# A change to a kernel

A Trainium2 kernel in raw Bass. Each change is traced through the code before it is run; then its result is given, and at the end why.

## The inputs

From the reference program:

~~~python
D_MODEL = 1024
BATCH = 1
SEQ = 256
DEPTH = 1
CHUNK = 64
Q_BLOCK = 2 * CHUNK
SB_HEADS = 8
SB_HEAD_DIM = 64
SB_WIDTH = SB_HEADS * SB_HEAD_DIM
SSM_GROUP = 16
SSM_WIDTH = 512
SSM_GROUPS = SSM_WIDTH // SSM_GROUP
SSM_STATE = 64
PLE_DIM = 256
N_EXPERTS = 32
TOP_K = 4
D_FF = D_MODEL
SWIGLU_LIMIT = 7.0
SWIGLU_ALPHA = 1.702
MOE_BLOCK = 256
EPS = 1e-6
IN_COLS = 3 * SB_WIDTH + SSM_WIDTH + 2 * D_MODEL
kernel_name = "hybrid_stickbreak_s5_moe_ple"
_drawn_inputs = setup_inputs
def setup_inputs(seed: int = 0) -> dict:
    key = jax.random.key(seed)
    ks = iter(jax.random.split(key, 40))
    f32 = jnp.float32
    L = DEPTH
    def nrm(shape, scale):
        return jax.random.normal(next(ks), shape, f32) * scale
    def gain(shape):
        return 1.0 + 0.05 * jax.random.normal(next(ks), shape, f32)
    n_idx = jnp.arange(SSM_STATE, dtype=f32)
    return {
        "x": nrm((BATCH, SEQ, D_MODEL), 1.0),
        "p": nrm((DEPTH, BATCH, SEQ, PLE_DIM), 1.0),
        "g_mix": gain((L, D_MODEL)),
        "w_in": nrm((L, D_MODEL, IN_COLS), D_MODEL ** -0.5),
        "g_q": gain((L, SB_HEAD_DIM)),
        "g_k": gain((L, SB_HEAD_DIM)),
        "w_attn_branch": nrm((L, SB_WIDTH, D_MODEL), SB_WIDTH ** -0.5),
        "a_re": -0.5 + nrm((L, SSM_GROUPS, SSM_STATE), 0.01),
        "a_im": math.pi * n_idx + nrm((L, SSM_GROUPS, SSM_STATE), 0.01),
        "log_dt": jax.random.uniform(next(ks), (L, SSM_GROUPS), f32,
                                     math.log(1e-3), math.log(1e-1)),
        "b_re": nrm((L, SSM_GROUPS, SSM_STATE, SSM_GROUP), (2 * SSM_GROUP) ** -0.5),
        "b_im": nrm((L, SSM_GROUPS, SSM_STATE, SSM_GROUP), (2 * SSM_GROUP) ** -0.5),
        "c_re": nrm((L, SSM_GROUPS, SSM_GROUP, SSM_STATE), (2 * SSM_STATE) ** -0.5),
        "c_im": nrm((L, SSM_GROUPS, SSM_GROUP, SSM_STATE), (2 * SSM_STATE) ** -0.5),
        "d_skip": gain((L, SSM_WIDTH)),
        "w_glu": nrm((L, SSM_WIDTH, 2 * D_MODEL), SSM_WIDTH ** -0.5),
        "b_glu": nrm((L, 2 * D_MODEL), 0.01),
        "w_out": nrm((L, D_MODEL, D_MODEL), D_MODEL ** -0.5),
        "g_ffn": gain((L, D_MODEL)),
        "w_router": nrm((L, D_MODEL, N_EXPERTS), D_MODEL ** -0.5),
        "b_router": nrm((L, N_EXPERTS), 0.01),
        "w_up": nrm((L, N_EXPERTS, D_MODEL, 2 * D_FF), D_MODEL ** -0.5),
        "b_up": nrm((L, N_EXPERTS, 2 * D_FF), 0.01),
        "w_down": nrm((L, N_EXPERTS, D_FF, D_MODEL), D_FF ** -0.5),
        "b_down": nrm((L, N_EXPERTS, D_MODEL), 0.01),
        "g_ple_gate": gain((L, D_MODEL)),
        "w_ple_gate": nrm((L, D_MODEL, D_MODEL), D_MODEL ** -0.5),
        "w_ple_proj": nrm((L, PLE_DIM, D_MODEL), PLE_DIM ** -0.5),
        "g_ple_post": gain((L, D_MODEL)),
    }
def setup_inputs(seed=0):
    import zlib
    import numpy as np
    out = dict(_drawn_inputs(seed))
    spreads = {}
    factors = {'g_q': 2.717,
     'g_k': 3.195,
     'a_re': 8.0,
     'b_re': 3.043,
     'b_im': 3.704,
     'b_glu': 5.382,
     'b_up': 8.0,
     'b_down': 8.0,
     'g_ple_gate': 6.874}
    for name, (base, spread) in spreads.items():
        noise = np.random.default_rng([zlib.crc32(name.encode()), seed]).standard_normal(out[name].shape)
        drawn = base * np.exp(spread * noise) if base else spread * noise
        out[name] = __import__('jax').numpy.asarray(drawn.astype(out[name].dtype))
    for name, factor in factors.items():
        out[name] = (out[name] * factor).astype(out[name].dtype)
    return out
~~~

## The kernel

This version passes the check below. Parts that the changes do not touch are left out, as marked.

~~~python
from contextlib import ExitStack
import concourse.bass as bass
from concourse import mybir
P = 128
HALF = P // 2
BANK = 512
NBANKS = 8
F32 = mybir.dt.float32
BF16 = mybir.dt.bfloat16
I32 = mybir.dt.int32
ALU = mybir.AluOpType
ACT = mybir.ActivationFunctionType
# ... lines 13 to 51 left out
def hybrid_layer(nc, x, p, g_mix, w_in, g_q, g_k, w_attn, a_re, a_im, log_dt, b_re, b_im, c_re, c_im, d_skip,
                 w_glu, b_glu, w_out, g_ffn, w_router, b_router, w_up, b_up, w_down, b_down,
                 g_ple_gate, w_ple_gate, w_ple_proj, g_ple_post, out):
    _, SEQ, D = x.shape
# ... lines 56 to 61 left out
    DH = g_q.shape[1]
# ... lines 63 to 70 left out
    with ExitStack() as ctx:
        def sem(name):
            return ctx.enter_context(nc.semaphore(name))
        def sb(name, cols, dt=F32):
# ... lines 75 to 88 left out
        bank = [ctx.enter_context(nc.psum_tensor(f"bank{i}", [P, BANK], F32)) for i in range(NBANKS)]
# ... lines 90 to 107 left out
        QT = area(A_QT, PAIRS, SEQ)
        KT = area(A_KT, PAIRS, SEQ)
# ... lines 110 to 176 left out
        P_DSKIP, P_BGLU, P_GQ, P_GK = 0, 4, 20, 21
# ... lines 178 to 180 left out
        GPLE = small[:, 538:538 + DT]
        SSQ = small[:, 112:120]
        RSTD = small[:, 120:128]
# ... lines 184 to 205 left out
        names = ("x_in_0 x_in_1 half_in gain_mix_in params_in later_in dt_in bc_in ident_set odd_set b_zero x_sq x_ms x_root x_normal dt_rows angle_set "
# ... lines 207 to 211 left out
                 "pt_full pt_set pp_full pp_set gt_full gt_set bias_full bias_add head_read early_half late_0 late_1 late_2 xt3_late xt3_again xt3_again_set gate_set gw_sum gm_sum gp_full gp_read pg_sum x3_set x3_sq x3_ms x3_root xt3_full xt3_set pg_full "
                 "pg_sig fin_set stored dve_step act_step pool_step").split()
        S = {n: sem(n) for n in names}
# ... lines 215 to 227 left out
        READ = {c: sem(f"read{c}") for c in (0, 1, 2, 4)} | {3: M["up_u"], 5: M["y_full"]}
# ... lines 229 to 252 left out
        OVER = [spot(E - 1, c) for c in range(PER_EXPERT)]
        GSIG = place(OVER[3])[:, 0:TB * D].rearrange("p (t d) -> p t d", t=TB)
        X3_SQ = place(OVER[3])[:, TB * D:2 * TB * D].rearrange("p (t d) -> p t d", t=TB)
        GW_SUM = [place(OVER[i // 2])[:, 2048 * (i % 2):2048 * (i % 2 + 1)].rearrange("p (k n) -> p k n", k=4) for i in range(4)]
        GM_SUM = [place(OVER[2])[:, 512 * i:512 * (i + 1)].rearrange("p (k n) -> p k n", k=4) for i in range(4)]
        KEPT = [place(OVER[2])[:, 512 * i:512 * (i + 1)] for i in range(4, 8)]
        def gate_rows(half, t):
            return XT3[:, 4 * half:4 * (half + 1), P * t:P * (t + 1)]
# ... lines 261 to 264 left out
        def expert_source(e, c, n=1):
            one = slice(e, e + 1) if isinstance(e, int) else bass.ds(e, 1)
# ... lines 267 to 285 left out
        def turn_tables(eng, st, lo, n, tmp_at):
            def tt(*a):
                return st.link(eng.tensor_tensor(*a))
            tiles = slice(lo, lo + n)
# ... lines 290 to 311 left out
        GX, UG, UU, WTB, ATB, YB = 0, 1, 2, 3, 4, 5
        SCATTER = (6, 7, WTB, ATB)
        SCATTER_LAST = (UU, WTB, ATB, YB)
        XT3B = (GX, 6, 7, UG)
        EMBED = (6, 7, YB, WTB)
        BIAS = (GX, ATB, 6, 7)
        PARTS = [(0, slice(0, 512), GX), (0, slice(512, D), 6), (1, slice(0, 512), 7), (1, slice(512, 768), UG),
                 (1, slice(768, D), UU)]
        FIRST_PARTS = [(0, slice(0, 512)), (0, slice(512, D)), (1, slice(512, D)), (1, slice(0, 256)), (1, slice(256, 512))]
# ... lines 321 to 331 left out
        def _(sp):
# ... lines 333 to 400 left out
            def load_piece(n, like, c):
# ... lines 402 to 405 left out
                if isinstance(n, int) and (n, c) in HALVES:
                    for h, sem in enumerate((S[HALVES[n, c]], arrived[spot(n, c)])):
                        if h == 1 and n == 1:
                            left(n, c)
                        cols = slice(h * PLACE // 2, (h + 1) * PLACE // 2)
# ... lines 411 to 442 left out
            def store(run):
                for i, (t, cols) in enumerate((FIRST_PARTS, [part[0:2] for part in PARTS])[run]):
                    sp.wait_ge(S["fin_set"], len(PARTS) * run + i + 1)
                    sp.dma_start(out[0, t * P:(t + 1) * P, cols], GSIG[:, t, cols]).then_inc(S["stored"], 16)
# ... lines 447 to 459 left out
        def _(pool):
# ... lines 461 to 495 left out
            for g in range(4):
                rows = slice(E * g, E * (g + 1))
# ... lines 498 to 519 left out
            for g in range(4):
                rows = slice(E * g, E * (g + 1))
# ... lines 522 to 526 left out
            pool.tensor_tensor(GW_SUM[0], gate_weights(0, 1), gate_weights(0, 0), ALU.subtract).then_inc(S["gw_sum"], 1)
# ... lines 528 to 531 left out
            pool.tensor_tensor(GW_SUM[1], gate_weights(1, 1), GW_SUM[0], ALU.subtract).then_inc(S["gw_sum"], 1)
            pool.tensor_tensor(GW_SUM[2], gate_weights(1, 1), gate_weights(0, 1), ALU.subtract).then_inc(S["gw_sum"], 1)
            pool.wait_ge(S["gw_sum"], 2)
            pool.tensor_tensor(GW_SUM[3], gate_weights(1, 0), GW_SUM[1], ALU.subtract).then_inc(S["gw_sum"], 1)
        @block.scalar
        def _(act):
# ... lines 538 to 543 left out
            act.activation(RSTD[:, 0:TB], ident[:, 0:TB], ACT.Sqrt)
# ... lines 545 to 547 left out
            for t in range(TB):
                act.wait_ge(S["x_ms"], t + 1)
                act.activation(RSTD[:, t:t + 1], SSQ[:, t:t + 1], ACT.Sqrt).then_inc(S["x_root"], 1)
            for i, job in enumerate(("q0", "q1", "k0", "k1")):
                wait_full(act, job)
                act.activation(SQ[:, i, :], ps(job)[:, :], ACT.Square).then_inc(S["head_sq"], 1)
                release(act.activation((Q, K)[i // 2][:, i % 2, :], ps(job)[:, :], ACT.Copy), job)
                if i == 0:
                    act.wait_ge(S["angle_set"], 1)
                    act.activation(S5[:, 12, :], S5[:, 10, :], ACT.Sin).then_inc(S["sine_set"], 1)
                    act.activation(S5[:, 13, :], S5[:, 10, :], ACT.Sin, scale=0.5).then_inc(S["sine_set"], 1)
            act.wait_ge(S["head_ms_all"], 1)
            act.activation(HSQ, HSQ, ACT.Sqrt).then_inc(S["head_root"], 1)
            for t in range(TB):
                wait_full(act, f"v{t}")
                release(act.activation(V[:, t, :], ps(f"v{t}")[:, :], ACT.Copy), f"v{t}")
            for r in range(2):
                wait_full(act, f"bt{r}")
                release(act.activation(BT[:, r, :, :], pairs(ps(f"bt{r}")[:, :], WT), ACT.Copy),
                        f"bt{r}")
            wait_full(act, "ct0")
            act.activation(CT[:, 0, :, :], pairs(ps("ct0")[:, :], WT), ACT.Copy)
            release(act.activation(CT[:, 1, :, :], pairs(ps("ct0")[:, :], WT), ACT.Copy, scale=-1.0),
                    "ct0")
            wait_full(act, "ct1")
            release(act.activation(CT[:, 2, :, :], pairs(ps("ct1")[:, :], WT), ACT.Copy, scale=-1.0),
                    "ct1")
            def gate(i):
                wait_full(act, f"g{i}")
                release(act.activation(GATE[:, 2 * i:2 * i + 2, :], pairs(ps(f"g{i}")[:, :]), ACT.Sigmoid), f"g{i}")
            BESIDE = {0: "u0", 1: "u1", 3: "g0", 5: "g1"}
            for s in range(PAIRS + 2):
# ... lines 580 to 596 left out
                if beside[0] == "u":
                    wait_full(act, beside)
                    release(act.activation(UT[:, 2 * i:2 * i + 2, :], pairs(ps(beside)[:, :]), ACT.Copy), beside)
                elif i < EARLY_GATES:
                    wait_full(act, beside)
                    release(act.activation(GATE[:, 2 * i:2 * i + 2, :], pairs(ps(beside)[:, :]), ACT.Copy), beside)
# ... lines 603 to 607 left out
            act.activation(early, early, ACT.Sigmoid).then_inc(S["early_gates_set"], 1)
# ... lines 609 to 613 left out
            for i in range(DT):
# ... lines 615 to 617 left out
                act.activation(SZ[:, i % 4, :], ps(f"glu{i}")[:, SEQ:2 * SEQ], ACT.Sigmoid,
# ... lines 619 to 621 left out
            for g in range(4):
                rows = slice(E * g, E * (g + 1))
                act.activation(BUP[rows, :].rearrange("p (m j) -> p m j", j=4),
                               BUP_IN[rows, :].rearrange("p (m h j) -> p h m j", h=2, j=4)[:, g % 2, :, :],
                               ACT.Copy).then_inc(S["up_bias_set"], 1)
# ... lines 627 to 631 left out
            def normal(t):
                act.wait_ge(S["x2_ms"], t + 1)
                act.activation(RSTD[:, 2 + t:3 + t], SSQ[:, 2 + t:3 + t], ACT.Sqrt).then_inc(S["x2_root"], 1)
                act.wait_ge(S["x2_normal"], t + 1)
                act.activation(XN[:, t, 0:512].rearrange("p (k m) -> p k m", k=4),
                               X2[:, t, 0:512].rearrange("p (m k) -> p k m", k=4),
                               ACT.Copy, scale=RSTD[:, 2 + t:3 + t]).then_inc(S["xn_set"], 1)
            def cast_first(i, h):
# ... lines 640 to 645 left out
                cols = slice(512 * h, 512 * (h + 1))
                act.activation(XB[0][:, i, cols], XN[:, 0, cols], ACT.Copy).then_inc(S["cast_first_set"], 1)
            def cast(i):
# ... lines 649 to 652 left out
                    act.wait_ge(S["xn_half"], 2)
                act.activation(XB[1][:, i, :], XN[:, 1, :], ACT.Copy).then_inc(S["cast_set"], 1)
            released(act, "outb")
            squared(0, slice(0, 512), 4)
            released(act, "outc")
            squared(0, slice(512, D), 2)
            normal(0)
            wait_full(act, "outc")
            cast_first(0, 0)
            cast_first(0, 1)
            act.wait_ge(S["prod_read"], 4)
            squared(1, slice(512, D), 3)
            cast_first(1, 0)
            released(act, "out3")
            squared(1, slice(0, 256), 6)
            cast_first(1, 1)
            cast_first(2, 0)
            cast_first(2, 1)
            released(act, "out4")
            squared(1, slice(256, 512), 7)
            normal(1)
            cast(0)
            act.wait_ge(S["top_set"], 1)
            for t in range(TB):
                act.activation(GATES[:, t, :], LOGIT[:, t, 0:E], ACT.Exp, bias=NTOP[:, t:t + 1]).then_inc(S["exp_set"], 1)
            cast(1)
            cast(2)
            def embeddings():
                act.wait_ge(S["pt_full"], 1)
                act.activation(PT_IN, pairs(bank[YB][:, :], PLE // P), ACT.Copy).then_inc(S["pt_set"], 1)
                act.wait_ge(S["gt_full"], 1)
                act.activation(GT, bank[ATB][:, 0:SEQ].rearrange("p (t n) -> p t n", t=TB),
                               ACT.Copy).then_inc(S["gt_set"], 1)
                for c in range(2):
                    act.wait_ge(S["pp_full"], TB * (c + 1))
                    for t in range(TB):
                        at = EMBED[TB * c + t]
                        act.activation(PLEV[:, t, 512 * c:512 * (c + 1)], bank[at][:, :], ACT.Copy)
                        act.activation(bank[at][:, :], bank[at][:, :], ACT.Square,
                                       accum_out=PSQ[:, TB * c + t:TB * c + t + 1]).then_inc(S["pp_set"], 1)
            def expert(m, n):
                act.wait_ge(m["g_set"], n + 1)
                act.activation(ACTS[:, 2, :], ACTS[:, 0, :], ACT.Silu, scale=ALPHA).then_inc(m["sig_set"], 1)
                for i, at in enumerate((ATB, UG)):
                    act.wait_ge(m["at_full"], n * 2 + i + 1)
                    act.activation(ACTT[:, 2 * i:2 * i + 2, :], pairs(bank[at][:, 0:2 * P], 2), ACT.Copy).then_inc(m["at_set"], 1)
                act.wait_ge(m["y_full"], n + 1)
                act.activation(Y, bank[YB][:, :], ACT.Copy).then_inc(m["y_set"], 1)
            act.activation(TABLE, SSQ[:, 0:1], ACT.Silu)
            with act.Fori(0, ASIDE) as e:
                expert(M, e)
            embeddings()
            expert(M, ASIDE)
            act.wait_ge(S["pp_ms"], 1)
            act.activation(PRT, PSQ[:, 0:TB], ACT.Sqrt).then_inc(S["pp_root"], 1)
            with act.Fori(ASIDE + 1, E) as e:
                expert(M, e)
            act.wait_ge(S["flag_set"], 1)
            crowd = act.value_load(flag[0:1, 0:1], min_val=0, max_val=SEQ)
            act.wait_ge(S["gate_gain_in"], 16)
            for i in (1, 3):
                act.wait_ge(S["xt3_full"], 3 + i // 2)
                for k in (2 * i, 2 * i + 1):
                    last = act.activation(XT3[:, k, :], bank[XT3B[i]][:, SEQ * (k % 2):SEQ * (k % 2 + 1)], ACT.Copy,
                                          scale=GPLE[:, k:k + 1])
                last.then_inc(S["xt3_late"], 1)
            def squares(run):
                for t in range(TB):
                    act.wait_ge(S["x3_set"], TB * run + t + 1)
                    act.activation(X3_SQ[:, t, :], X2[:, t, :], ACT.Square, accum_out=SSQ[:, 4 + t:5 + t]).then_inc(S["x3_sq"], 1)
                act.wait_ge(S["x3_ms"], 2 * run + 1)
                act.activation(RSTD[:, 4:6], SSQ[:, 4:6], ACT.Sqrt).then_inc(S["x3_root"], 1)
                act.wait_ge(S["x3_ms"], 2 * run + 2)
            def keep(i, full_by, at):
                act.wait_ge(S["gp_full"], full_by)
                act.activation(KEPT[i], bank[at][:, :], ACT.Copy).then_inc(S["gp_read"], 1)
            def gated(i):
                t, cols = FIRST_PARTS[i]
                act.wait_ge(S["pg_sum"], i + 1)
                act.activation(GSIG[:, t, cols], GSIG[:, t, cols], ACT.Sigmoid,
                               scale=RSTD[:, 4 + t:5 + t]).then_inc(S["pg_sig"], 1)
            squares(0)
            keep(0, 1, GX)
            gated(0)
            keep(1, 3, 7)
# ... lines 738 to 746 stand in the diff
                        expert(M, E + e * PASSES + j)
                squares(1)
                for i, (t, cols, at) in enumerate(PARTS):
                    act.wait_ge(S["pg_full"], i + 1)
                    act.activation(GSIG[:, t, cols], bank[at][:, 0:cols.stop - cols.start], ACT.Sigmoid,
                                   scale=RSTD[:, 4 + t:5 + t]).then_inc(S["pg_sig"], 1)
        @block.vector
        def _(dve):
            st = Steps(dve, S["dve_step"])
            T = lambda i: S5[:, i, :]
            def ts(*a):
                return st.link(dve.tensor_scalar(*a))
            def tt(*a):
                return st.link(dve.tensor_tensor(*a))
            def stt(*a):
                return st.link(dve.scalar_tensor_tensor(*a))
            def mean_plus_eps(ap, n):
                return dve.tensor_scalar(ap, ap, 1.0 / n, EPS, ALU.mult, ALU.add)
            wait_full(dve, "gm")
            release(dve.tensor_copy(GMIX, ps("gm")[:, 0:DT]), "gm")
            dve.wait_ge(S["ident_set"], 1)
            for t in range(TB):
                dve.wait_ge(S["x_sq"], t + 1)
                mean_plus_eps(SSQ[:, t:t + 1], D).then_inc(S["x_ms"], 1)
                dve.wait_ge(S["x_root"], t + 1)
                st.link(dve.reciprocal(RSTD[:, t:t + 1], RSTD[:, t:t + 1]))
                dve.tensor_scalar(DIAG[:, t, :], ident[:, :], RSTD[:, t:t + 1], None, ALU.mult).then_inc(S["x_normal"], 1)
                if t == 0:
                    dve.wait_ge(S["dt_in"], 16)
                    dve.tensor_copy(PR[32:48, :].rearrange("p (q n) -> p q n", q=2),
                                    spread(LDT[32:48, :], N)).then_inc(S["dt_rows"], 1)
            released(dve, "gm")
            for t in range(TB):
                wait_full(dve, f"rs{t}")
                release(dve.tensor_copy(ROOTS[:, t, :], ps(f"rs{t}")[:, 0:P]), f"rs{t}")
                released(dve, f"rs{t}")
                for half in range(2):
                    job = f"ht{2 * t + half}"
                    wait_full(dve, job)
                    for k in range(4 * half, 4 * half + 4):
                        at = P * (k % 4)
                        last = dve.scalar_tensor_tensor(HT[:, k, t * P:(t + 1) * P], ps(job)[:, at:at + P], GMIX[:, k:k + 1],
                                                        ROOTS[:, t, :], ALU.mult, ALU.mult)
                    release(last, job)
            wait_full(dve, "par")
            release(dve.tensor_copy(PAR, ps("par")[:, 0:NPAR]), "par")
            released(dve, "par")
            def expm1(y, v, z):
                ts(z, v, 1.0 / 2 ** SQUARINGS, None, ALU.mult)
                ts(y, z, 1.0 / TAYLOR, 1.0, ALU.mult, ALU.add)
                for k in range(TAYLOR - 1, 1, -1):
                    stt(y, y, 1.0 / k, z, ALU.mult, ALU.mult)
                    ts(y, y, 1.0, None, ALU.add)
                tt(y, y, z, ALU.mult)
                for _ in range(SQUARINGS):
                    stt(y, y, 2.0, y, ALU.add, ALU.mult)
            LR, LI = PAR[:, P_ARE:P_ARE + TILES], PAR[:, P_AIM:P_AIM + TILES]
            expm1(T(0), PAR[:, P_LDT:P_LDT + TILES], T(1))
            ts(T(0), T(0), 1.0, None, ALU.add)
            tt(T(2), LR, T(0), ALU.mult)
            tt(T(3), LI, T(0), ALU.mult)
            expm1(T(4), T(2), T(1))
            ts(RHO, T(4), 1.0, None, ALU.add)
            ts(T(5), T(3), 1.0 / TWO_PI, None, ALU.mult)
            ts(T(5), T(5), ROUNDER, None, ALU.add)
            ts(T(5), T(5), -ROUNDER, None, ALU.add)
            stt(T(10), T(5), -TWO_PI_HI, T(3), ALU.mult, ALU.add)
            stt(T(10), T(5), -TWO_PI_MID, T(10), ALU.mult, ALU.add)
            stt(T(10), T(5), -TWO_PI_LO, T(10), ALU.mult, ALU.add)
            dve.tensor_scalar(T(10), T(10), PI_F32, -PI_F32, ALU.min, ALU.max).then_inc(S["angle_set"], 1)
# ... lines 817 to 867 left out
            for i in range(4):
                job = f"{'qk'[i // 2]}t{i % 2}"
                wait_full(dve, job)
                dst, col, scale = ((QT, P_GQ, DH ** -0.5), (KT, P_GK, 1.0))[i // 2]
                t = i % 2
                release(dve.tensor_scalar(dst[:, :, t * P:(t + 1) * P], pairs(ps(job)[:, :], PAIRS), PAR2[:, col:col + 1],
                                          scale, ALU.mult, ALU.mult), job)
# ... lines 875 to 954 left out
            def at(e):
                return slice(e, e + 1) if isinstance(e, int) else bass.ds(e, 1)
# ... lines 957 to 975 left out
            def choose(t):
                wait_full(dve, f"lg{t}")
                release(dve.scalar_tensor_tensor(LOGIT[:, t, 0:E], ps(f"lg{t}")[:, 0:E], RSTD[:, 2 + t:3 + t], BROUT,
# ... lines 979 to 992 left out
            def scaled_half(t):
                dve.tensor_scalar(XN[:, t, 512:].rearrange("p (k m) -> p k m", k=4),
                                  X2[:, t, 512:].rearrange("p (m k) -> p k m", k=4),
                                  RSTD[:, 2 + t:3 + t], None, ALU.mult).then_inc(S["xn_half"], 1)
            dve.wait_ge(S["x_again"], 16 * TB)
            def add_product(t, c, job, full_by=None):
                if full_by is None:
                    wait_full(dve, job)
                else:
                    dve.wait_ge(S["prod_full"], full_by)
# ... lines 1003 to 1018 left out
            dve.reciprocal(RSTD[:, 2:3], RSTD[:, 2:3]).then_inc(S["x2_normal"], 1)
# ... lines 1020 to 1026 left out
            add_output("out3", 1, slice(0, 256))
# ... lines 1028 to 1033 left out
            add_output("out4", 1, slice(256, 512))
# ... lines 1035 to 1038 left out
            dve.reciprocal(RSTD[:, 3:4], RSTD[:, 3:4]).then_inc(S["x2_normal"], 1)
# ... lines 1040 to 1045 left out
            dve.tensor_tensor(XS[:, 0:4, :], pairs(bank[GX][:, 0:4 * CAP], 4), spread(GFFN[:, 0:4], CAP),
# ... lines 1047 to 1057 left out
            def gathered(m, n):
                dve.wait_ge(m["gx_full"], n + 1)
                dve.tensor_tensor(XS, pairs(bank[GX][:, :], DT), spread(GFFN, CAP),
                                  ALU.mult).then_inc(m["xs_set"], 1)
            def activate(m, n):
                dve.wait_ge(m["up_g"], n + 1)
                dve.tensor_scalar(ACTS[:, 0, :], bank[UG][:, :], LIMIT, None, ALU.min).then_inc(m["g_set"], 1)
                dve.wait_ge(m["up_u"], n + 1)
                dve.tensor_scalar(ACTS[:, 1, :], bank[UU][:, :], LIMIT, -LIMIT, ALU.min, ALU.max).then_inc(m["dve_step"], 1)
# ... lines 1067 to 1082 left out
                    part = X2[:, t, 512 * c:512 * (c + 1)]
                    at = (SCATTER_LAST if last else SCATTER)[q]
                    dve.tensor_tensor(part, part, bank[at][:, :], ALU.add).then_inc(m["sc_add"], 1)
                    if last and c == 1:
                        dve.wait_ge(m["sc_add"], n * 4 + q + 1)
                        dve.memset(MARK, 0.0).then_inc(S["x3_set"], 1)
            def expert(m, n, last=False):
                if not last:
                    select(m, n + 1, SLOT[:, 0:CAP])
                select_weighted(m, n, SLOT[:, 0:CAP])
                activate(m, n)
                if not last:
                    gathered(m, n + 1)
                weights_back(m, n)
                if not last:
                    pick(m, n + 1)
                else:
                    dve.wait_ge(S["gate_gain_in"], 16)
                    for i in (0, 2):
                        dve.wait_ge(S["xt3_full"], 1 + i // 2)
                        turned_rows((i,)).then_inc(S["xt3_set"], 1)
                add_up(m, n, last)
            dve.wait_ge(S["exp_set"], TB)
            dve.wait_ge(S["chosen_set"], 2)
            tt(GATES, GATES, CHOSEN, ALU.mult)
            st.link(dve.tensor_reduce(SUM[:, 0:TB], GATES, AX, ALU.add))
            st.link(dve.reciprocal(SUM[:, 0:TB], SUM[:, 0:TB]))
            tt(GATES, GATES, spread(SUM[:, 0:TB], E), ALU.mult)
            dve.tensor_copy(GATES4.rearrange("p t (g e) -> p t g e", g=4),
                            GATES.unsqueeze(2).broadcast_to([P, TB, 4, E])).then_inc(S["gates_ready"], 1)
            dve.wait_ge(S["gates_ready"], 1)
            st.did(dve.tensor_scalar(GATES, GATES, 1.0 / ALPHA, None, ALU.mult))
            st.settle()
            rest(1)
            dve.wait_ge(S["cast_first_set"], 6)
            dve.wait_ge(S["cast_set"], 3)
            expert(M, 0)
            with dve.Fori(1, ASIDE) as e:
                expert(M, e)
            for q in range(4):
                t, c = divmod(q, 2)
                dve.wait_ge(S["bias_full"], q + 1)
                part = X2[:, t, 512 * c:512 * (c + 1)]
                dve.tensor_tensor(part, part, bank[BIAS[q]][:, :], ALU.add).then_inc(S["bias_add"], 1)
            expert(M, ASIDE)
            dve.wait_ge(S["pp_set"], 2 * TB)
            tt(PSQ[:, 0:TB], PSQ[:, 0:TB], PSQ[:, TB:2 * TB], ALU.add)
            mean_plus_eps(PSQ[:, 0:TB], D).then_inc(S["pp_ms"], 1)
            dve.wait_ge(S["pp_root"], 1)
            st.link(dve.reciprocal(PRT, PRT))
            dve.wait_ge(S["post_in"], 16)
            for t in range(TB):
                st.did(dve.scalar_tensor_tensor(PLEV[:, t, :], PLEV[:, t, :], PRT[:, t:t + 1], GPOST, ALU.mult, ALU.mult))
            st.settle()
            with dve.Fori(ASIDE + 1, E - 1) as e:
                expert(M, e)
            dve.wait_ge(S["flag_set"], 1)
            crowd = dve.value_load(flag[0:1, 0:1], min_val=0, max_val=SEQ)
            expert(M, E - 1, True)
            def mean_of_squares(run):
                dve.wait_ge(S["x3_sq"], TB * (run + 1))
                mean_plus_eps(SSQ[:, 4:6], D).then_inc(S["x3_ms"], 1)
            def inverse_roots(run):
                dve.wait_ge(S["x3_root"], run + 1)
                dve.reciprocal(RSTD[:, 4:6], RSTD[:, 4:6]).then_inc(S["x3_ms"], 1)
            def scaled(i, t, cols):
                dve.wait_ge(S["pg_sig"], i + 1)
                dve.tensor_tensor(GSIG[:, t, cols], GSIG[:, t, cols], PLEV[:, t, cols], ALU.mult).then_inc(S["gate_set"], 1)
            def added(i, t, cols):
                dve.wait_ge(S["gate_set"], i + 1)
                dve.tensor_tensor(GSIG[:, t, cols], GSIG[:, t, cols], X2[:, t, cols], ALU.add).then_inc(S["fin_set"], 1)
# ... lines 1154 to 1163 stand in the diff
            dve.wait_ge(S["gm_sum"], 1)
            dve.tensor_tensor(GM_SUM[1], GM_SUM[0], gate_rows(0, 0), ALU.subtract).then_inc(S["gm_sum"], 1)
            mean_of_squares(0)
            dve.wait_ge(S["gm_sum"], 2)
            dve.tensor_tensor(GM_SUM[3], gate_rows(1, 0), GM_SUM[1], ALU.subtract).then_inc(S["gm_sum"], 1)
            dve.tensor_tensor(GM_SUM[2], gate_rows(0, 0), gate_rows(0, 1), ALU.subtract).then_inc(S["gm_sum"], 1)
            inverse_roots(0)
            dve.wait_ge(S["gp_read"], 1)
            dve.wait_ge(S["gp_full"], 2)
            dve.tensor_tensor(GSIG[:, 0, 0:512], bank[6][:, :], KEPT[0], ALU.add).then_inc(S["pg_sum"], 1)
            finish(0, *FIRST_PARTS[0])
            dve.wait_ge(S["gp_read"], 3)
            dve.wait_ge(S["gp_full"], 5)
            dve.tensor_tensor(GSIG[:, 0, 512:], bank[7][:, :], KEPT[2], ALU.add).then_inc(S["pg_sum"], 1)
# ... lines 1178 to 1189 stand in the diff
                dve.wait_ge(S["gp_full"], 8)
                with dve.Fori(0, E) as e:
                    with dve.Fori(0, PASSES) as j:
                        n = E + e * PASSES + j
                        slots = SLOT[:, bass.ds(j * CAP + CAP, CAP)]
                        select(M, e, slots)
                        select_weighted(M, e, slots)
                        pick(M, e)
                        gathered(M, n)
                        activate(M, n)
                        weights_back(M, n)
                        add_up(M, n)
                dve.wait_ge(M["sc_add"], 4 * E * (PASSES + 1))
                for t in range(TB):
                    dve.memset(MARK, 0.0).then_inc(S["x3_set"], 1)
                    dve.wait_ge(S["x3_set"], TB + t + 1)
                dve.wait_ge(S["xt3_again"], 1)
                turned_rows(range(4)).then_inc(S["xt3_again_set"], 1)
                mean_of_squares(1)
                inverse_roots(1)
                for i, (t, cols, _) in enumerate(PARTS):
                    finish(len(PARTS) + i, t, cols)
        @block.tensor
        def _(pe):
            I = ident[:, :]
            def take(job):
                at, use = BANKS[job]
                if use:
                    pe.wait_ge(free[at], use)
                return bank[at]
            def done(ins, job):
                return ins.then_inc(full[BANKS[job][0]], 1)
            def arrive(key):
                at, use = TURN[key]
                pe.wait_ge(arrived[at], 16 * (use + 1))
            def raw(i):
                t, half = divmod(i, 2)
                b = take(f"ht{i}")
                pe.wait_ge(S[f"x_in_{t}"], 16)
                for k in range(4):
                    last = pe.transpose(b[:, P * k:P * (k + 1)], X[:, t, P * (4 * half + k):P * (4 * half + k + 1)], I)
                done(last, f"ht{i}")
            def roots(t):
                b = take(f"rs{t}")
                pe.wait_ge(S["x_normal"], t + 1)
                done(pe.matmul(b[:, 0:P], ONES, DIAG[:, t, :], start=True, stop=True), f"rs{t}")
            def parameters(job, rows, n):
                done(pe.transpose(take(job)[:, 0:n], rows[0:n, :], I[0:n, 0:n]), job)
            pe.wait_ge(S["ident_set"], 1)
            raw(0)
            raw(1)
            pe.wait_ge(S["gain_mix_in"], 16)
            parameters("gm", GM, DT)
            roots(0)
            raw(2)
            raw(3)
            roots(1)
            pe.wait_ge(S["params_in"], 16 * 2)
            pe.wait_ge(S["dt_rows"], 1)
            parameters("par", PR, NPAR)
            def columns(job, key, a, parts, rhs, n=DT, halves=(0, 1)):
                b = ps(job) if 0 not in halves else take(job)
                for i in halves:
                    m = parts[i]
                    for k in range(n):
                        last = pe.matmul(b[:, SEQ * i:SEQ * (i + 1)], weight(key, a)[:, k, P * m:P * (m + 1)], rhs[:, k, :],
                                         start=(k == 0), stop=(k == n - 1))
                if 1 in halves:
                    done(last, job)
            def tokens(name, t):
                n = "qkv".index(name)
# ... lines 1261 to 1302 left out
            def s5_in(blk):
                bs = [take(f"x{4 * blk + j}") for j in range(4)]
                for r in range(2):
                    for j in range(4):
                        rows = slice(32 * j, 32 * j + 32)
# ... lines 1308 to 1321 left out
            for s in range(PAIRS + 2):
                if s < PAIRS:
                    zs = [take(f"z{2 * s + q}") for q in range(2)]
                    for k, (lo, n) in enumerate(((0, SEQ), (P, P))):
                        for q in range(2):
                            rows = slice(DH * q, DH * (q + 1))
                            pe.matmul(zs[q][:, SEQ * k:SEQ * k + n], KT[rows, s, P * k:P * (k + 1)], QT[rows, s, lo:lo + n],
                                      start=(k == 0), stop=False, skip_group_check=True)
                    for q in range(2):
                        for k in range(2):
                            last = pe.matmul(zs[q][:, SEQ * k:SEQ * k + P], ident_b[:, :], hide_b[:, :],
                                             start=False, stop=True, skip_group_check=True)
                        done(last, f"z{2 * s + q}")
                if 1 <= s <= PAIRS:
                    for h in (2 * s - 2, 2 * s - 1):
                        b, sp = ps(f"z{h}"), SOFT[:, h % 4, :]
                        pe.wait_ge(S["sp_set"], h + 1)
                        pe.matmul(b[:, 0:SEQ], neg_tri[:, :], sp[:, 0:SEQ], start=False, stop=True, skip_group_check=True)
                        pe.matmul(b[:, P:SEQ], neg_ones[:, :], sp[:, SEQ:], start=False, stop=True, skip_group_check=True)
                        pe.matmul(b[:, SEQ:SEQ + P], neg_tri[:, :], sp[:, SEQ:], start=False, stop=True,
                                  skip_group_check=True).then_inc(S["cum_full"], 1)
# ... lines 1343 to 1398 left out
            def product(job, of, w, ks=range(4), start=False, stop=True, cols=slice(0, 512)):
                b = ps(job)[:, 0:cols.stop - cols.start]
                for k in ks:
                    last = pe.matmul(b, of[:, k, :], w[:, k, cols], start=start and k == 0, stop=stop and k == 3,
                                     skip_group_check=True)
# ... lines 1404 to 1420 left out
            def up_bias(m, n):
                pe.wait_ge(m["pick_set"], n + 1)
                for w in range(2):
                    for h in range(2):
                        rows = slice(E * (2 * w + h), E * (2 * w + h + 1))
                        pe.matmul(bank[UG + w][HALF * h:HALF * (h + 1), :], PICK[rows, :], BUP[rows, :], start=True, stop=False)
            def gather_first(t, ds):
                for d in ds:
                    to = bank[GX if d < 4 else YB][:, CAP * (d % 4):CAP * (d % 4 + 1)]
                    if t == 0:
                        for part in range(3):
                            pe.matmul(to, XB[0][:, part, P * d:P * (d + 1)], SELB[:, 0, :],
                                      start=(d % 4 == 0 and part == 0), stop=False, skip_group_check=True)
                    else:
                        last = pe.matmul(to, XN[:, 1, P * d:P * (d + 1)], SELF, start=False, stop=True, skip_group_check=True)
# ... lines 1436 to 1464 left out
            done(product("out3", quarter(1, 1), W_SUM[3], start=True, cols=slice(0, 256)), "out3")
# ... lines 1466 to 1472 left out
            product("out4", quarter(1, 1), W_SUM[3], ks=(0, 1), start=True, cols=slice(256, 512))
            released(pe, "out3")
            turn("xt3", 1, 0, 2)
            product("out4", quarter(1, 1), W_SUM[3], ks=(2,), cols=slice(256, 512))
# ... lines 1477 to 1480 left out
            done(product("out4", quarter(1, 1), W_SUM[3], ks=(3,), cols=slice(256, 512)), "out4")
# ... lines 1482 to 1487 left out
            vacant(GX)
# ... lines 1489 to 1493 left out
            vacant(UG, UU)
# ... lines 1495 to 1510 left out
            def gather(m, n):
                pe.wait_ge(m["sel_set"], n + 1)
                for d in range(DT):
                    for i in range(3 * TB):
                        part, t = divmod(i, TB)
                        last = pe.matmul(bank[GX][:, CAP * d:CAP * (d + 1)], XB[t][:, part, P * d:P * (d + 1)], SELB[:, t, :],
# ... lines 1517 to 1520 left out
            def up(m, n, piece_in, beside=None, first=False):
# ... lines 1522 to 1525 left out
                for c in range(4):
# ... lines 1527 to 1532 left out
                    for k in (2 * c, 2 * c + 1):
                        if halves and k == 2 * c + 1:
                            piece_in(c)
                        for w in range(2):
                            for h in range(2):
                                columns = piece[:, k % 2, F * w:F * (w + 1)].rearrange("p (m h j) -> p h m j", h=2, j=4)
                                last = pe.matmul(bank[UG + w][HALF * h:HALF * (h + 1), :].rearrange("p (m j) -> p m j", j=4),
# ... lines 1540 to 1548 left out
            def turn_ahead(i, alone=False):
                for k in (2 * i, 2 * i + 1):
                    rows = X2[:, :, 512 * (k // 4):512 * (k // 4 + 1)].rearrange("p t (m k) -> p t k m", k=4)
                    for t in range(TB):
                        at = SEQ * (k % 2) + P * t
                        last = pe.matmul(bank[XT3B[i]][:, at:at + P], rows[:, t, k % 4, :], I,
                                         start=(k % 2 == 0 and t == 0), stop=alone, is_transpose=True, skip_group_check=True)
                return last
            def scatter_turned():
                for k in (0, 4, 1, 5, 2, 6, 3, 7):
                    rows = slice(HALF * (k // 4), HALF * (k // 4 + 1))
                    last = pe.matmul(bank[XT3B[k // 2]][:, SEQ * (k % 2):SEQ * (k % 2 + 1)],
                                     Y[rows, :].rearrange("p (m k) -> p k m", k=4)[:, k % 4, :],
                                     WSELT[rows, :, :].rearrange("p t n -> p (t n)"), start=False, stop=True,
                                     skip_group_check=True)
                    if k % 2:
                        last.then_inc(S["xt3_full"], 1)
            def down(m, n, piece_in, bias_of_next=True):
                pe.wait_ge(m["act_set"], n + 1)
                rows = ACTS[:, 1, :].rearrange("p (m j) -> p j m", j=4)
                for i, at in enumerate((ATB, UG)):
# ... lines 1570 to 1599 left out
                for q in range(4):
                    t, c = divmod(q, 2)
                    rows = slice(HALF * c, HALF * (c + 1))
# ... lines 1603 to 1618 left out
            def embeddings():
# ... lines 1620 to 1640 left out
                for q in range(4):
                    own = slice(E * q, E * (q + 1))
# ... lines 1643 to 1646 left out
                    gather_first(1, (6, 7)).then_inc(M["gx_full"], 1)
                    head_count()
            up(M, 0, ring_piece(0), beside=rest_of_first, first=True)
            pe.wait_ge(S["cast_set"], 3)
            gather(M, 1)
            vacant(WTB, ATB, YB, 6, 7)
            pe.wait_ge(S["flag_set"], 1)
            down(M, 0, ring_piece(0))
            for n in range(1, FIRST):
                up(M, n, ring_piece(n))
                gather(M, n + 1)
                down(M, n, ring_piece(n))
            with pe.Fori(0, (LAST - FIRST) // PERIOD) as g:
                with pe.If(g == (ASIDE - FIRST) // PERIOD):
                    embeddings()
                for j in range(FIRST, FIRST + PERIOD):
                    n = g * PERIOD + j
                    here = ring_piece(j, g)
                    up(M, n, here)
                    gather(M, n + 1)
                    down(M, n, here)
            for n in range(LAST, E - 1):
                up(M, n, ring_piece(n))
                gather(M, n + 1)
                down(M, n, ring_piece(n))
            crowd = pe.value_load(flag[0:1, 0:1], min_val=0, max_val=SEQ)
            up(M, E - 1, ring_piece(E - 1))
            pe.wait_ge(M["sc_add"], 4 * (E - 1))
            for i in range(3):
                turn_ahead(i)
            down(M, E - 1, ring_piece(E - 1), bias_of_next=False)
            def gate(part, ks):
                t, cols, at = PARTS[part]
                for k in ks:
                    last = pe.matmul(bank[at][:, 0:cols.stop - cols.start], XT3[:, k, P * t:P * (t + 1)],
                                     WPG[k // (DT // 2)][:, k % (DT // 2), cols],
                                     start=(k == 0), stop=(k == DT - 1))
                if ks[-1] == DT - 1:
                    last.then_inc(S["pg_full"], 1)
            def gates():
                for ks in (range(4), range(4, DT)):
                    for part in range(2):
                        gate(part, ks)
                for part in range(2, len(PARTS)):
                    gate(part, range(DT))
            def gate_product(at, of, w, ks=range(4), start=False, cols=slice(0, 512)):
                b = bank[at][:, 0:cols.stop - cols.start]
                for k in ks:
                    last = pe.matmul(b, of[:, k, :], w[:, k, cols], start=start and k == 0, stop=(k == 3), skip_group_check=True)
                return last
            pe.wait_ge(S["xt3_set"], 1)
            pe.wait_ge(arrived[GATE_AT[0]], 16 * LOAD[E, 0])
            gate_product(GX, gate_rows(0, 0), gate_weights(0, 0), (0, 1), start=True)
            pe.wait_ge(S["xt3_late"], 1)
            gate_product(GX, gate_rows(0, 0), gate_weights(0, 0), (2, 3)).then_inc(S["gp_full"], 1)
            pe.wait_ge(S["xt3_set"], 2)
            pe.wait_ge(S["xt3_late"], 2)
            pe.wait_ge(arrived[GATE_AT[1]], 16 * LOAD[E, 1])
            gate_product(6, gate_rows(1, 0), gate_weights(1, 0), start=True).then_inc(S["gp_full"], 1)
            pe.wait_ge(S["gm_sum"], 1)
            pe.wait_ge(S["gw_sum"], 1)
            gate_product(7, GM_SUM[0], GW_SUM[0], start=True).then_inc(S["gp_full"], 1)
            pe.wait_ge(S["gp_read"], 1)
            pe.wait_ge(S["gm_sum"], 2)
            pe.wait_ge(S["gw_sum"], 2)
            gate_product(GX, GM_SUM[1], GW_SUM[1]).then_inc(S["gp_full"], 1)
            pe.wait_ge(S["gp_read"], 2)
            pe.wait_ge(S["gm_sum"], 3)
            gate_product(7, GM_SUM[3], gate_weights(1, 1)).then_inc(S["gp_full"], 1)
            pe.wait_ge(S["gp_read"], 3)
            pe.wait_ge(S["gm_sum"], 4)
# ... lines 1718 to 1726 stand in the diff
                    with pe.Fori(0, PASSES) as j:
                        n = E + e * PASSES + j
                        gather(M, n)
                        up_bias(M, n)
                        here = over_piece(e * PASSES + j)
                        up(M, n, here)
                        down(M, n, here, bias_of_next=False)
                pe.wait_ge(S["x3_set"], 2 * TB)
                for i in range(4):
                    last = turn_ahead(i, True)
                last.then_inc(S["xt3_again"], 1)
                pe.wait_ge(S["xt3_again_set"], 1)
                gates()
_INS = ["x", "p", "g_mix", "w_in", "g_q", "g_k", "w_attn_branch", "a_re", "a_im", "log_dt", "b_re", "b_im", "c_re", "c_im",
        "d_skip", "w_glu", "b_glu", "w_out", "g_ffn", "w_router", "b_router", "w_up", "b_up", "w_down", "b_down",
        "g_ple_gate", "w_ple_gate", "w_ple_proj", "g_ple_post"]
_OUTS = [((1, 256, 1024), "float32")]
def kernel(**inputs):
    import numpy as _np
    import concourse.bacc as _bacc
    from concourse import mybir as _mybir
    from concourse.bass_utils import run_bass_kernel_spmd as _run
    nc = _bacc.Bacc("TRN2", target_bir_lowering=False, num_devices=1)
    arrays, args = {}, []
    for name in _INS:
        a = _np.ascontiguousarray(inputs[name])
        arrays[f"in_{name}_dram"] = a
        args.append(nc.dram_tensor(f"in_{name}_dram", a.shape, _mybir.dt.from_np(a.dtype), kind="ExternalInput").ap())
    for i, (shape, dtype) in enumerate(_OUTS):
        dt = _mybir.dt.from_np(_np.dtype(dtype))
        args.append(nc.dram_tensor(f"out_{i}_dram", shape, dt, kind="ExternalOutput").ap())
    hybrid_layer(nc, *args)
    r = _run(nc, [arrays], core_ids=[0])
    got = tuple(r.results[0][f"out_{i}_dram"] for i in range(len(_OUTS)))
    return got[0]
~~~

## The check

Each version is built for the chip and then run in the instruction-level simulator with its race detector on. The run must end, and the outputs must be finite and agree with the reference within bounds. A version can fail by a data race, a semaphore race, a deadlock, NaN or inf, wrong values, a read of memory that it has not written, or a refusal by the build. The simulator fills memory that was never written with NaN and refuses most reads of bytes that still belong to an earlier tile. The race detector takes semaphore waits and drains, with what follows from them, as order. Queue order serves between TensorE's matmuls and transposes, except in the row-tile case below; on another engine it does not order a compute instruction's write after an earlier compute instruction's read, whatever the distance. It also counts as data races, when nothing orders them, two engines on one PSUM bank and 32-partition quadrant, reads included; two matmuls from different row tiles of one tiling mode into one bank and quadrant; and two Pool instructions in which different Q7 cores both read or both write the same 16 partitions, the cores being counted from each operand's start partition. A wait on an engine's compute instruction covers its earlier compute instructions. Most reads of SBUF or PSUM bytes last written under another tensor's name are refused, padding included.

## Change 1, to the kernel above

~~~diff
--- before.py
+++ after.py
@@ -738,9 +738,10 @@
             keep(2, 4, GX)
             gated(1)
             gated(2)
-            keep(3, 6, GX)
             gated(3)
-            gated(4)
+            t, cols = FIRST_PARTS[4]
+            act.wait_ge(S["gp_full"], 8)
+            act.activation(GSIG[:, t, cols], bank[GX][:, cols], ACT.Sigmoid, scale=RSTD[:, 4 + t:5 + t]).then_inc(S["pg_sig"], 1)
             with act.If(crowd > CAP):
                 with act.Fori(0, E) as e:
                     with act.Fori(0, PASSES) as j:
@@ -1154,10 +1155,6 @@
             def finish(i, t, cols):
                 scaled(i, t, cols)
                 added(i, t, cols)
-            def last_sum(h):
-                cols = slice(256 * h, 256 * (h + 1))
-                dve.wait_ge(S["gp_full"], 7 + h)
-                dve.tensor_tensor(GSIG[:, 1, cols], bank[(UG, UU)[h]][:, 0:256], KEPT[3][:, cols], ALU.add).then_inc(S["pg_sum"], 1)
             dve.wait_ge(S["xt3_late"], 2)
             dve.wait_ge(S["xt3_set"], 2)
             dve.tensor_tensor(GM_SUM[0], gate_rows(0, 1), gate_rows(1, 1), ALU.add).then_inc(S["gm_sum"], 1)
@@ -1178,12 +1175,13 @@
             finish(1, *FIRST_PARTS[1])
             dve.wait_ge(S["gp_full"], 6)
             dve.tensor_tensor(GSIG[:, 1, 512:], bank[GX][:, :], KEPT[1], ALU.add).then_inc(S["pg_sum"], 1)
+            dve.tensor_copy(KEPT[3][:, 0:256], bank[GX][:, 0:256]).then_inc(S["gp_read"], 1)
             scaled(2, *FIRST_PARTS[2])
             dve.wait_ge(S["gp_read"], 4)
-            last_sum(0)
+            dve.wait_ge(S["gp_full"], 7)
+            dve.tensor_tensor(GSIG[:, 1, 0:256], bank[UG][:, 0:256], KEPT[3][:, 0:256], ALU.add).then_inc(S["pg_sum"], 1)
             added(2, *FIRST_PARTS[2])
             scaled(3, *FIRST_PARTS[3])
-            last_sum(1)
             added(3, *FIRST_PARTS[3])
             finish(4, *FIRST_PARTS[4])
             with dve.If(crowd > CAP):
@@ -1718,9 +1716,13 @@
             pe.wait_ge(S["gw_sum"], 3)
             gate_product(GX, GM_SUM[2], GW_SUM[2]).then_inc(S["gp_full"], 1)
             pe.wait_ge(S["gw_sum"], 4)
-            for h in range(2):
-                gate_product((UG, UU)[h], gate_rows(1, 1), GW_SUM[3], start=True,
-                             cols=slice(256 * h, 256 * (h + 1))).then_inc(S["gp_full"], 1)
+            gate_product(UG, gate_rows(1, 1), GW_SUM[3], start=True, cols=slice(0, 256)).then_inc(S["gp_full"], 1)
+            pe.wait_ge(S["gp_read"], 4)
+            pe.wait_ge(S["pg_sum"], 3)
+            for k in range(4):
+                last = pe.matmul(bank[GX][:, 256:512], gate_rows(1, 1)[:, k, :], GW_SUM[3][:, k, 256:512], start=False,
+                                 stop=(k == 3), skip_group_check=True)
+            last.then_inc(S["gp_full"], 1)
             with pe.If(crowd > CAP):
                 pe.wait_ge(S["pg_sig"], len(PARTS))
                 with pe.Fori(0, E) as e:
~~~

### Trace

1. The diff, hunk by hunk.
   - ACT: `keep(3, 6, GX)` and `gated(4)` go. A wait for `gp_full` 8 and a Sigmoid from `bank[GX][:, 256:512]` into `GSIG[:, 1, 256:512]` come in, incrementing `pg_sig`.
   - DVE helper: `last_sum` goes (banks UG and UU, `gp_full` 7 and 8, `KEPT[3]`, `pg_sum`).
   - DVE body: a `tensor_copy` of GX columns 0:256 to `KEPT[3][:, 0:256]` increments `gp_read`. One UG sum waits for `gp_full` 7. The second sum is gone.
   - PE: UG keeps the columns 0:256 product. Columns 256:512 now accumulate into GX, after waits for `gp_read` 4 and `pg_sum` 3.

2. The `gp_full` count on PE is run by hand: GX opening gives 1, bank 6 gives 2, bank 7 gives 3, GX with `GM_SUM[1]` gives 4, bank 7 with `GM_SUM[3]` gives 5, and `gate_product(GX, GM_SUM[2], GW_SUM[2])` gives 6. The new code makes UG the 7th and the GX tail the 8th. The total stays 8, so `dve.wait_ge(S["gp_full"], 8)` in the crowd branch is still reachable.

3. Is the arithmetic of part 4 unchanged? Before, columns 256:512 were GX at count 6, kept in `KEPT[3]`, plus `gate_rows(1, 1)` times `GW_SUM[3]` columns 256:512 through UU. Now the same product over k = 0..3 is added into GX columns 256:512. `FIRST_PARTS[4]` is `(1, slice(256, 512))`, so ACT reads `bank[GX][:, 256:512]`, 256 columns into 256 columns, with `RSTD[:, 5:6]`. That scale is the one `gated(4)` used.

4. Do those matmuls add or overwrite? The first GX product has `start=True` at k = 0 over all 512 columns and 128 partitions, which sets the bits. The later products on GX have start false. `start=True` on UG for count 7 clears bits of UG's bank only; the Trainium skill's PSUM page confines the clear to the 2 KiB bank holding the output. GX's bits at 256:512 are therefore set, and all four matmuls add. A DVE read of GX in between does not alter the bits.

5. Does the GX write meet a reader in the same bank? The readers after count 6 are both on DVE: the sum with `KEPT[1]`, which makes `pg_sum` 3, and the new `tensor_copy`, which makes `gp_read` 4. PE waits for both before the tail. ACT's last earlier GX read is `keep(2, 4, GX)`, `gp_read` 3, which PE already waits for before count 6. ACT's new read follows count 8, whose increment sits on the last matmul, k = 3. No pair is unordered here.

6. Could `gp_read`, now incremented by two engines, be met by different increments? ACT gives 1, 2, 3. DVE executes `dve.wait_ge(S["gp_read"], 3)` before the sum of part 1, and its own increment comes after that wait. So the DVE increment cannot stand in for any of ACT's three, and waits of 1, 2 and 3 keep their meaning. The value 4 needs all four. `pg_sum` stays DVE's alone and `pg_sig` ACT's alone.

7. Pending order of `pg_sum`: part 0 gives 1, part 1 gives 2, part 2 gives 3, the UG sum gives 4. `gated(3)` waits for 4, and the only wait for 5 was `gated(4)`, which is gone. `pg_sig` still reaches 5: four from `gated(0..3)` and one from the new Sigmoid. `finish(4)` waits for `pg_sig` 5, so `GSIG` part 4 is written by ACT before DVE multiplies it.

8. Is there a cycle?
   - DVE after `finish(1)` needs `pg_sig` 2, from ACT's `gated(1)`, which needs `pg_sum` 2, already issued.
   - DVE then waits for `gp_full` 6, which needs `gp_read` 3, `gm_sum` 4 and `gw_sum` 3, all earlier.
   - DVE sums, copies (`gp_read` 4), and `scaled(2)` waits for `pg_sig` 3, from `gated(2)` on `pg_sum` 3.
   - Count 7 on PE needs only `gw_sum` 4; DVE then gives `pg_sum` 4 and ACT runs `gated(3)`.
   - Count 8 needs `gp_read` 4 and `pg_sum` 3, both before any DVE wait on count 8. ACT then gives `pg_sig` 5.
   
   Every wait is fed by an earlier instruction, so the chain drains.

9. `KEPT[3]` on DVE: its region is floats 3584:4096 of `place(OVER[2])`, clear of `GM_SUM` (0:2048) and the other `KEPT` slices. The expert weights that lay there were read by PE in `down` or `up`, before count 6, and DVE waited for 6. The copy is read by DVE behind `dve.wait_ge(S["gp_read"], 4)`, which supplies the same-engine read-after-write wait. The read covers 0:256 only, exactly what was written. A PSUM source and an SBUF destination are legal for DVE, and the UG sum has one PSUM input.

10. ACT's direct write of `GSIG[:, 1, 256:512]`: the place held weights read by PE earlier. The ACT wait for `gp_full` 8 covers those reads, PE matmuls completing in program order. `X3_SQ` is the other 2048 floats of that place, and no earlier gate access names these GSIG bytes. `RSTD` was ready by `x3_ms` 2, awaited in `squares(0)`.

11. What did the removed UU use and `pg_sum` 5 protect in the crowd branch? PE enters after `pg_sig` 5, then rewrites GX and UG. GX's last read is the ACT Sigmoid that makes `pg_sig` 5. The UG read on DVE makes `pg_sum` 4, awaited by `gated(3)` before ACT's fifth increment, so it is covered transitively. UU has no gate reader left. The `sp` loads of the branch are in left-out lines; the visible `store` waits for `fin_set`, whose five increments remain in the same order.

12. The reorder of `added(2)`, `scaled(3)`, `added(3)`: `gate_set` goes 3, 4, 5 and `fin_set` 3, 4, 5 as before, each `added(i)` waiting for i + 1. Python scoping: `t, cols` were already assigned in the ACT body by the `PARTS` loop, and the nested helpers take or bind their own.

13. UG before count 7: its earlier reader is ACT's copy for i = 3, which makes `xt3_late` 2, awaited by PE. That closes as a point unaffected by the change.

14. Weighing: no fault was found. The riskiest new access is PE's accumulation into GX columns 256:512 while DVE reads GX. It is closed by `pe.wait_ge(S["gp_read"], 4)` with `pe.wait_ge(S["pg_sum"], 3)`. The second risk, the mixed `gp_read` increments, is closed by DVE's earlier wait for 3. The forecast is that the version passes.

Verdict before the run: it passes the check (chance of passing: 93 in 100).

### Result

The version passed the check.

## Why change 1 passed

A near version failed with a data race:

~~~text
PsumBankConflict: PSUM bank conflict (core 0): Activation READ(bank0) and the earlier DVE READ(bank0) both use PSUM bank 0, partitions 0-31, and nothing orders them: the earlier instruction is DVE instruction #813 and engine Activation is only synchronized with DVE instructions through #810.
Prior Instruction I-1976 : DVE TensorTensor wait:S[gp_full]>=6 out=[dt.float32@ring_set+1536:[[36864, 128], [1, 512]]] in=[dt.float32@bank0_set:[[512, 128], [1, 512]], dt.float32@ring_set+35328:[[36864, 128], [1, 512]]] op=AluOpType.add  update:S[pg_sum]++1
[cut]
~~~

From that version to this one:

~~~diff
--- before.py
+++ after.py
@@ -724,7 +724,7 @@
                 act.activation(RSTD[:, 4:6], SSQ[:, 4:6], ACT.Sqrt).then_inc(S["x3_root"], 1)
                 act.wait_ge(S["x3_ms"], 2 * run + 2)
-            def keep(i, full_by, at, n=512):
+            def keep(i, full_by, at):
                 act.wait_ge(S["gp_full"], full_by)
-                act.activation(KEPT[i][:, 0:n], bank[at][:, 0:n], ACT.Copy).then_inc(S["gp_read"], 1)
+                act.activation(KEPT[i], bank[at][:, :], ACT.Copy).then_inc(S["gp_read"], 1)
             def gated(i):
                 t, cols = FIRST_PARTS[i]
@@ -738,5 +738,4 @@
             keep(2, 4, GX)
             gated(1)
-            keep(3, 6, GX, 256)
             gated(2)
             gated(3)
@@ -1177,4 +1176,5 @@
             dve.wait_ge(S["gp_full"], 6)
             dve.tensor_tensor(GSIG[:, 1, 512:], bank[GX][:, :], KEPT[1], ALU.add).then_inc(S["pg_sum"], 1)
+            dve.tensor_copy(KEPT[3][:, 0:256], bank[GX][:, 0:256]).then_inc(S["gp_read"], 1)
             scaled(2, *FIRST_PARTS[2])
             dve.wait_ge(S["gp_read"], 4)
~~~

The riskiest spot is PSUM bank GX after `gp_full` reaches 6, because two engines may not use one bank and quadrant unordered, reads included; the message and the Trainium skill's PSUM page agree on this rule. Here DVE alone reads GX at that point: the sum with `KEPT[1]` (`pg_sum` 3), then `dve.tensor_copy(KEPT[3][:, 0:256], bank[GX][:, 0:256])` (`gp_read` 4). PE waits for `gp_read` 4 and `pg_sum` 3 before it adds columns 256:512, and ACT's Sigmoid waits for `gp_full` 8, so both DVE reads precede PE's write and ACT's read.

The near version had `keep(3, 6, GX, 256)` before `gated(2)`. That ACT copy and the DVE sum both waited only for `gp_full` 6. The message names the DVE TensorTensor I-1976 as the earlier read of bank0 and says that Activation is synchronized with DVE only through #810, short of #813; the ACT instruction is cut, but it is likely this copy. Hunk 2 removes it and hunk 3 gives the copy to DVE, the engine that already reads the bank.

In the original kernel `keep(3, 6, GX)` stood after `gated(2)`, whose wait for `pg_sum` 3 ordered it behind the same DVE sum. The columns stay right because `start=False` adds onto bits that the first GX product set.

On a chip. No chip run of this version is shown, and a pass in the simulator leaves that open.

The trace in hindsight. Step 5 decided it: both GX reads after count 6 are on DVE and PE waits for both before the tail. Step 6 rightly closed the mixed `gp_read` increments with DVE's wait for 3.
Step 11, "UU has no gate reader left": the crowd branch still reads it through `PARTS`; only the first run's reader is gone.
Step 12, "already assigned in the ACT body by the PARTS loop": that loop comes after the new lines, which assign `t, cols` themselves. Step 12 also speaks of a reorder of `added(2)`, `scaled(3)`, `added(3)`: the diff keeps their order and only takes `last_sum(1)` from between the last two.
Steps 9, 10 and 11 leaned on left-out lines for earlier weight reads and `sp` loads. The pass settles the doubts about GX order, `gp_read` and the values for this run; whether the run entered the crowd branch is not shown.

To carry over. When a PSUM evacuation moves between engines or ahead of a wait, check each pair of engines that read that bank, since two reads released by the same semaphore value are not ordered with each other.
